# A change to a kernel

A Trainium2 kernel in Tile. Each change is traced through the code before it is run; then its result is given, and at the end why.

## The inputs

From the reference program:

~~~python
D_MODEL = 1024
BATCH = 1
SEQ = 256
DEPTH = 2
ATTN_HEADS = 8
ATTN_HEAD_DIM = 128
ATTN_WIDTH = ATTN_HEADS * ATTN_HEAD_DIM
MOBA_BLOCK = 256
MOBA_TOPK = 3
MOBA_QUERY_BLOCK = 32
SSM_HEADS = 16
SSM_HEAD_DIM = 64
SSM_WIDTH = SSM_HEADS * SSM_HEAD_DIM
SSM_GROUPS = 2
SSM_STATE = 128
SSM_CONV = 4
SSM_CHUNK = 128
SSM_CONV_CH = SSM_WIDTH + 2 * SSM_GROUPS * SSM_STATE
SGU_GROUPS = 8
SGU_GROUP_DIM = 128
SGU_WIDTH = SGU_GROUPS * SGU_GROUP_DIM
SGU_CHUNK = 128
N_BRANCHES = 3
FFN_HIDDEN = 2816
NORM_EPS = 1e-6
IN_SIZES = (ATTN_WIDTH, ATTN_WIDTH, ATTN_WIDTH, SSM_WIDTH, SSM_CONV_CH, SSM_HEADS,
            SGU_WIDTH, SGU_WIDTH, N_BRANCHES * D_MODEL)
IN_COLS = sum(IN_SIZES)
kernel_name = "hybrid_moba_ssd_gmlp_macaron_block"
F32 = jnp.float32
_drawn_inputs = setup_inputs
def setup_inputs(seed: int = 0) -> dict:
    key = jax.random.key(seed)
    ks = jax.random.split(key, 32)
    L = DEPTH
    def nrm(k, shape, scale):
        return jax.random.normal(k, shape, F32) * scale
    def gain(k, shape):
        return 1.0 + 0.05 * jax.random.normal(k, shape, F32)
    dt0 = jnp.exp(jax.random.uniform(ks[9], (L, SSM_HEADS), F32)
                  * (jnp.log(0.1) - jnp.log(0.001)) + jnp.log(0.001))
    return {
        "x": jax.random.normal(ks[0], (BATCH, SEQ, D_MODEL), F32),
        "ffn1_pre_g": gain(ks[1], (L, D_MODEL)),
        "ffn1_w_gu": nrm(ks[2], (L, D_MODEL, 2 * FFN_HIDDEN), D_MODEL ** -0.5),
        "ffn1_w_down": nrm(ks[3], (L, FFN_HIDDEN, D_MODEL), FFN_HIDDEN ** -0.5),
        "ffn1_post_g": gain(ks[4], (L, D_MODEL)),
        "mix_pre_g": gain(ks[5], (L, D_MODEL)),
        "w_in": nrm(ks[6], (L, D_MODEL, IN_COLS), D_MODEL ** -0.5),
        "conv_w": nrm(ks[7], (L, SSM_CONV, SSM_CONV_CH), SSM_CONV ** -0.5),
        "conv_b": nrm(ks[8], (L, SSM_CONV_CH), 0.02),
        "dt_bias": dt0 + jnp.log(-jnp.expm1(-dt0)),
        "a_log": jnp.log(jax.random.uniform(ks[10], (L, SSM_HEADS), F32, 1.0, 16.0)),
        "d_skip": gain(ks[11], (L, SSM_HEADS)),
        "ssm_norm_g": gain(ks[12], (L, SSM_WIDTH)),
        "sgu_ln_g": gain(ks[13], (L, SGU_WIDTH)),
        "sgu_ln_b": nrm(ks[14], (L, SGU_WIDTH), 0.02),
        "sgu_w": nrm(ks[15], (L, SGU_GROUPS, SGU_CHUNK, SGU_CHUNK), SGU_CHUNK ** -0.5),
        "sgu_b": gain(ks[16], (L, SGU_GROUPS, SGU_CHUNK)),
        "p_attn": nrm(ks[17], (L, ATTN_WIDTH, D_MODEL), ATTN_WIDTH ** -0.5),
        "p_ssm": nrm(ks[18], (L, SSM_WIDTH, D_MODEL), SSM_WIDTH ** -0.5),
        "p_sgu": nrm(ks[19], (L, SGU_WIDTH, D_MODEL), SGU_WIDTH ** -0.5),
        "w_out": nrm(ks[20], (L, D_MODEL, D_MODEL), D_MODEL ** -0.5),
        "mix_post_g": gain(ks[21], (L, D_MODEL)),
        "ffn2_pre_g": gain(ks[22], (L, D_MODEL)),
        "ffn2_w_gu": nrm(ks[23], (L, D_MODEL, 2 * FFN_HIDDEN), D_MODEL ** -0.5),
        "ffn2_w_down": nrm(ks[24], (L, FFN_HIDDEN, D_MODEL), FFN_HIDDEN ** -0.5),
        "ffn2_post_g": gain(ks[25], (L, D_MODEL)),
    }
def setup_inputs(seed=0):
    import zlib
    import numpy as np
    out = dict(_drawn_inputs(seed))
    spreads = {}
    factors = {'conv_b': 2.718, 'sgu_ln_g': 3.265, 'sgu_ln_b': 8.0}
    for name, (base, spread) in spreads.items():
        noise = np.random.default_rng([zlib.crc32(name.encode()), seed]).standard_normal(out[name].shape)
        drawn = base * np.exp(spread * noise) if base else spread * noise
        out[name] = __import__('jax').numpy.asarray(drawn.astype(out[name].dtype))
    for name, factor in factors.items():
        out[name] = (out[name] * factor).astype(out[name].dtype)
    return out
~~~

## The kernel

This version passes the check below.

~~~python
from contextlib import ExitStack
import numpy as np
import concourse.bass as bass
import concourse.tile as tile
from concourse import mybir
from concourse._compat import with_exitstack
F32 = mybir.dt.float32
BF16 = mybir.dt.bfloat16
F32R = mybir.dt.float32r
AF = mybir.ActivationFunctionType
ALU = mybir.AluOpType
AX = mybir.AxisListType
P = 128
L = 2
S = 256
NT = S // P
D = 1024
KD = D // P
FF = 2816
KF = FF // P
NH = 8
HD = 128
SH = 16
SP = 64
SG = 2
CT = 12
EPS = 1e-6
NEG = -1e30
C_GELU = 0.7978845608028654
A_GELU = 0.044715
FCH = [512] * 5 + [256]
C_ID, C_TRI, C_MASK, C_D0, C_D1, C_N = 0, 128, 256, 384, 512, 768
G_F1, G_MX, G_F2, G_SSM, G_CW, G_CB, G_SB, G_N = 0, 8, 16, 24, 32, 80, 92, 100
RAW, SPLIT, HOLD, LEAD, NEAR = 4, 10, 6, 2, 3
B4, B2 = 19, 6
@with_exitstack
def trunk(ctx, tc, a):
    nc = tc.nc
    V, A, G, T = nc.vector, nc.scalar, nc.gpsimd, nc.tensor
    cst = ctx.enter_context(tc.tile_pool(name="cst", bufs=1))
    ring = ctx.enter_context(tc.tile_pool(name="ring", bufs=1))
    big = ctx.enter_context(tc.tile_pool(name="big", bufs=1))
    sm = ctx.enter_context(tc.tile_pool(name="sm", bufs=2))
    psum = ctx.enter_context(tc.tile_pool(name="psum", bufs=1, space=bass.MemoryType.PSUM))
    ctx.enter_context(tc.manual_schedule())
    def b4(name, shape=(P, 1024), dt=F32):
        return big.tile(list(shape), dt, name=name, tag="b4", bufs=B4)
    def b2(name, shape=(P, 512), dt=F32):
        return big.tile(list(shape), dt, name=name, tag="b2", bufs=B2)
    def acc(name):
        return psum.tile([P, 512], F32, name=name, tag="acc", bufs=6)
    def accs(name):
        slots = {}
        def dst(key, t):
            if (key, t) not in slots:
                slots[key, t] = acc(name)
            return slots[key, t]
        return slots, dst
    def tr(name):
        return psum.tile([P, 512], F32, name=name, tag="tr", bufs=2)
    def small(name, n, dt=F32, bufs=2):
        return sm.tile([P, n], dt, name=name, tag=name, bufs=bufs)
    con = cst.tile([P, C_N], F32, name="con")
    par = cst.tile([P, L, G_N], F32, name="par")
    h = [cst.tile([P, D], F32, name=f"h{t}") for t in range(NT)]
    nc.scalar.dma_start(con, a["con"])
    nc.scalar.dma_start(par, a["par"].rearrange("l p g -> p l g"))
    for t in range(NT):
        nc.sync.dma_start(h[t], a["x"][t * P:(t + 1) * P, :])
    ident, tri, mask = (con[:, o:o + P] for o in (C_ID, C_TRI, C_MASK))
    alibi = [con[:, C_D0:C_D1], con[:, C_D1:C_N]]
    hpar = cst.tile([P, L, 3, SH], F32, name="hpar")
    nc.gpsimd.dma_start(hpar, bass.AP(tensor=a["hpar"].tensor, offset=a["hpar"].offset,
                                      ap=[[0, P], [1, L * 3 * SH]]))
    ones = cst.tile([P, P], F32, name="ones")
    G.memset(ones, 1.0)
    nhalf = cst.tile([P, 1], F32, name="nhalf")
    G.memset(nhalf, -0.5)
    trir = cst.tile([P, P], F32R, name="trir")
    def row(name, l, width=D):
        t = b4(f"row_{name}{l}")
        src = a[name]
        nc.gpsimd.dma_start(t[:, :width], bass.AP(tensor=src.tensor, offset=src.offset + l * width,
                                                  ap=[[0, P], [1, width]]))
        return t
    tasks = []
    def spawn(g, wait=0):
        e = [g, wait, False]
        tasks.append(e)
        return e
    def step(e):
        try:
            e[1] = next(e[0]) or 0
        except StopIteration:
            e[2] = True
            tasks.remove(e)
    def tick():
        for e in list(tasks):
            if e[2]:
                continue
            if e[1] > 0:
                e[1] -= 1
            else:
                step(e)
    def finish(*es):
        for e in es:
            while not e[2]:
                step(e)
    blocks = []
    for l in range(L):
        for n in range(44):
            blocks.append(a["gu1"][l, n])
        for n in range(KF):
            blocks.append(a["dn1"][l, n])
        for n in range(84 + 32):
            blocks.append(a["mix"][l, n])
        for n in range(44):
            blocks.append(a["gu2"][l, n])
        for n in range(KF):
            blocks.append(a["dn2"][l, n])
    NB = len(blocks)
    raws, parts = {}, {}
    todo = []
    def load(i):
        if i < NB:
            raws[i] = ring.tile([P, 1024], F32, name="raw", tag="raw", bufs=RAW)
            nc.sync.dma_start(raws[i], blocks[i])
    def split(i):
        if i >= NB:
            return
        hi = ring.tile([P, 1024], F32R, name="whi", tag="whi", bufs=SPLIT)
        lo = ring.tile([P, 1024], F32R, name="wlo", tag="wlo", bufs=SPLIT)
        w = raws.pop(i)
        A.copy(hi, w)
        V.tensor_tensor(lo, w, hi.bitcast(F32), op=ALU.subtract)
        parts[i] = (hi, lo)
        load(i + RAW)
    def done(i):
        del parts[i]
        todo.append(i + SPLIT)
    def need(i):
        while i not in parts:
            split(todo.pop(0))
    lead = [0]
    chains = [0]
    def pump():
        tick()
        if todo and (chains[0] == 0 or todo[0] - lead[0] <= NEAR):
            split(todo.pop(0))
    pos = [0]
    def unit(i, t, items, xh, xl, dst):
        hi, lo = parts[i]
        for k, off, n, key, first, last in items:
            o = dst(key, t)[:, :n]
            T.matmul(o, xh(k, t), hi[:, off:off + n], start=first, stop=False)
            T.matmul(o, xh(k, t), lo[:, off:off + n], start=False, stop=False)
            T.matmul(o, xl(k, t), hi[:, off:off + n], start=False, stop=last)
    def gemm(items, xh, xl, dst, head=0, tail=0, on_done=None):
        n = len(items)
        i0 = pos[0]
        pos[0] += n
        order = [(j, t, items[j]) for j in range(head, n - tail) for t in range(NT)]
        def by_tile(lo, hi):
            keys = sorted({it[3] for j in range(lo, hi) for it in items[j]})
            out = []
            for t in range(NT):
                if t == 0:
                    out += [(j, t, [it for it in items[j] if it[3] == key]) for key in keys for j in range(lo, hi)]
                else:
                    out += [(j, t, items[j]) for j in range(lo, hi)]
            return [p for p in out if p[2]]
        order = by_tile(0, head) + order + by_tile(n - tail, n)
        final = {j: n_ for n_, (j, _, _) in enumerate(order)}
        for n_, (j, t, part) in enumerate(order):
            need(i0 + j)
            lead[0] = max(lead[0], i0 + j)
            unit(i0 + j, t, part, xh, xl, dst)
            if final[j] == n_:
                done(i0 + j)
            if on_done is not None:
                for it in part:
                    if it[5]:
                        on_done(it[3], t)
            pump()
    def chunk(key, kt=KD, n=512):
        per = 1024 // n
        return [[(b * per + j, j * n, n, key, b * per + j == 0, b * per + j == kt - 1) for j in range(per)]
                for b in range(kt // per)]
    def rsqrt(ss, name, scale, eps=EPS, coef=1.0):
        ss = list(ss)
        v = small(name + "v", 1)
        G.tensor_scalar(v, ss[0], scale / coef ** 2, eps / coef ** 2, op0=ALU.mult, op1=ALU.add)
        if len(ss) > 1:
            G.tensor_scalar(v, ss[1], scale / coef ** 2, v, op0=ALU.mult, op1=ALU.add)
        r = small(name, 1, bufs=4)
        G.tensor_tensor(r, v, nhalf, op=ALU.pow)
        return r
    def sumsq(src, name):
        ss = small(name, 1, bufs=6)
        junk = b2("junk", (P, src.shape[-1]), BF16)
        A.activation(junk, src, AF.Square, accum_out=ss)
        return ss
    def to_parts(src, hi, lo, gcol=None, scale=None):
        for q in range(2):
            ps = tr("xtr")
            for j in range(4):
                k = q * 4 + j
                T.transpose(ps[:, j * P:(j + 1) * P], src[:, k * P:(k + 1) * P], ident)
            if gcol is None:
                o_h, o_l = (x[:, q * 4:q * 4 + 4, :] for x in (hi, lo))
                p3 = ps.rearrange("p (k t) -> p k t", k=4)
                if scale is None:
                    A.copy(o_h, p3)
                    V.tensor_tensor(o_l, p3, o_h.bitcast(F32), op=ALU.subtract)
                else:
                    A.activation(o_h, p3, AF.Copy, scale=scale)
                    V.scalar_tensor_tensor(o_l, p3, scale, o_h.bitcast(F32), op0=ALU.mult, op1=ALU.subtract)
            else:
                o_h, o_l = (x[:, q * 4:q * 4 + 4, :] for x in (hi, lo))
                xg = b2("xg", (P, 4, P))
                V.tensor_tensor(xg, ps.rearrange("p (k t) -> p k t", k=4),
                                gcol[:, q * 4:q * 4 + 4, None].to_broadcast([P, 4, P]), op=ALU.mult)
                A.copy(o_h, xg)
                V.tensor_tensor(o_l, xg, o_h.bitcast(F32), op=ALU.subtract)
            yield 0
    class XT:
        def __init__(self, name):
            self.hi, self.lo = {}, {}
            self.name = name
        def new(self, t):
            self.hi[t] = b4(f"{self.name}h{t}", (P, KD, P), F32R)
            self.lo[t] = b4(f"{self.name}l{t}", (P, KD, P), F32R)
            return self.hi[t], self.lo[t]
        def h(self, k, t):
            return self.hi[t][:, k, :]
        def l(self, k, t):
            return self.lo[t][:, k, :]
    def pre(t, x, r2, gcol):
        yield from to_parts(h[t], *x.new(t), gcol=gcol)
        yield 1
        r2[t] = rsqrt([sumsq(h[t], "s2")], "r2", 1.0 / D)
    class After:
        def __init__(self, slots, nxt):
            self.slots, self.nxt, self.ready, self.tasks = slots, nxt, set(), {}
        def __call__(self, key, t):
            self.ready.add((key, t))
            if t not in self.tasks:
                self.tasks[t] = spawn(self.run(t, *self.nxt))
        def run(self, t, grow, coef, x, r2, gcol, out):
            ss, pg = [], []
            for q in range(2):
                while (q, t) not in self.ready:
                    yield 0
                ss.append(sumsq(self.slots[q, t], "s1"))
                g = b2("pg")
                V.tensor_tensor(g, self.slots[q, t], grow[:, q * 512:q * 512 + 512], op=ALU.mult)
                pg.append(g)
                if q == 1:
                    chains[0] += 1
            r = rsqrt(ss, "r1", 1.0 / D, coef=coef)
            for q in range(2):
                c = slice(q * 512, q * 512 + 512)
                V.scalar_tensor_tensor(h[t][:, c], pg[q], r, h[t][:, c], op0=ALU.mult, op1=ALU.add)
                if out is not None:
                    nc.sync.dma_start(out[t * P:(t + 1) * P, c], h[t][:, c])
            if out is None:
                yield LEAD
                yield from to_parts(h[t], *x.new(t), gcol=gcol)
            chains[0] -= 1
            if out is None:
                yield 1
                r2[t] = rsqrt([sumsq(h[t], "s2")], "r2", 1.0 / D)
    def ffn(x, r2, nxt):
        hT = {}
        es = {}
        def evac(c, t, g, u, w):
            s = b2("silu")
            A.activation(s[:, :w], g[:, :w], AF.Silu, scale=r2[t])
            while u() is None:
                yield 0
            hh = b2("hh")
            V.scalar_tensor_tensor(hh[:, :w], u()[:, :w], r2[t], s[:, :w], op0=ALU.mult, op1=ALU.mult)
            yield 2
            n = w // P
            pt = tr("htr")
            for j in range(n):
                T.transpose(pt[:, j * P:(j + 1) * P], hh[:, j * P:(j + 1) * P], ident)
            if c not in hT:
                hT[c] = (b4("hTh", (P, NT, 4, P), F32R), b4("hTl", (P, NT, 4, P), F32R))
            hi, lo = (z[:, t, :n, :] for z in hT[c])
            p3 = pt[:, :w].rearrange("p (k t) -> p k t", k=n)
            A.copy(hi, p3)
            V.tensor_tensor(lo, p3, hi.bitcast(F32), op=ALU.subtract)
        def gated(c, w):
            slots, dst = accs("gu")
            full = {}
            def on_done(key, t):
                if key == 0:
                    es[c, t] = spawn(evac(c, t, slots[0, t], lambda: full.get(t), w))
                else:
                    full[t] = slots[1, t]
            gemm(chunk(0, n=w) + chunk(1, n=w), x.h, x.l, dst, head=HOLD if c == 0 else 0, on_done=on_done)
        for c, w in enumerate(FCH):
            gated(c, w)
        items = [[(k, 512 * j, 512, j, k == 0, k == KF - 1) for j in range(2)] for k in range(KF)]
        def hx(i):
            def get(k, t):
                finish(es[k // 4, t])
                return hT[k // 4][i][:, t, k % 4, :]
            return get
        slots, dst = accs("dn")
        after = After(slots, nxt)
        gemm(items, hx(0), hx(1), dst, tail=HOLD, on_done=after)
        return after.tasks
    def mixer(l, x, r2, nxt):
        pl = par[:, l, :]
        def project(name, head=0, nch=1):
            slots, dst = accs(name)
            items = []
            for c in range(nch):
                items += chunk(c)
            gemm(items, x.h, x.l, dst, head=head)
            return [[slots[c, t] for t in range(NT)] for c in range(nch)]
        halfr, rq = {}, {}
        def factors():
            for t in range(NT):
                halfr[t] = small("halfr", 1, bufs=4)
                G.tensor_scalar(halfr[t], r2[t], 0.5, 0.0, op0=ALU.mult, op1=ALU.add)
                rq[t] = small("rq", 1, bufs=4)
                G.tensor_scalar(rq[t], r2[t], float(HD) ** -0.5, 0.0, op0=ALU.mult, op1=ALU.add)
        def tokens(ps, scales, name):
            out = []
            for t in range(NT):
                o = b2(name)
                A.activation(o, ps[t], AF.Copy, scale=scales[t])
                out.append(o)
            return out
        def transposed(toks, place, eng):
            for t in range(NT):
                ps = tr("ctr")
                for j in range(4):
                    T.transpose(ps[:, j * P:(j + 1) * P], toks[t][:, j * P:(j + 1) * P], ident)
                p3 = ps.rearrange("p (k t) -> p k t", k=4)
                if eng == "a":
                    A.copy(place(t), p3)
                else:
                    V.tensor_copy(place(t), p3)
                yield 0
        xs = {}
        bc = {}
        st = {}
        def conv(c, ps):
            toks = tokens(ps, r2, "xtok")
            xpad = b4("xpad", (P, 4, 260))
            G.memset(xpad[:, :, 0:3], 0.0)
            yield 2
            yield from transposed(toks, lambda t: xpad[:, :, 3 + t * P:3 + (t + 1) * P], "a")
            o = b4("conv", (P, 4, S))
            w = lambda j, k: pl[:, G_CW + 4 * (4 * c + j) + k:G_CW + 4 * (4 * c + j) + k + 1]
            for j in range(4):
                ct = 4 * c + j
                A.activation(o[:, j, :], xpad[:, j, 3:3 + S], AF.Identity, scale=w(j, 3),
                             bias=pl[:, G_CB + ct:G_CB + ct + 1])
            for jj in (0, 2):
                for k in range(3):
                    for j in (jj, jj + 1):
                        V.scalar_tensor_tensor(o[:, j, :], xpad[:, j, k:k + S], w(j, k), o[:, j, :],
                                               op0=ALU.mult, op1=ALU.add)
                yield 1
            oT = b4("convs", (P, 4, S))
            A.activation(oT, o, AF.Silu)
            yield 5
            if c < 2:
                for t in range(NT):
                    if t not in xs:
                        xs[t] = b4(f"xs{t}")
                    pt = tr("xstr")
                    for j in range(4):
                        T.transpose(pt[:, j * P:(j + 1) * P], oT[:, j, t * P:(t + 1) * P], ident)
                    A.copy(xs[t][:, 512 * c:512 * c + 512], pt)
                    yield 0
            else:
                bc["T"] = oT
                pt = tr("btr")
                for g in range(SG):
                    T.transpose(pt[:, g * P:(g + 1) * P], oT[:, g, 0:P], ident)
                bc["b"] = b2("btok", (P, SG * P))
                A.copy(bc["b"], pt[:, :SG * P])
        def dt_project():
            raw = small("dtraw", KD * SH, bufs=1)
            nc.gpsimd.dma_start(raw, a["wdt"][l])
            hi, lo = small("dthi", KD * SH, F32R, 1), small("dtlo", KD * SH, F32R, 1)
            V.tensor_copy(hi, raw)
            V.tensor_tensor(lo, raw, hi.bitcast(F32), op=ALU.subtract)
            return hi, lo
        def dt_task(wdt):
            hi, lo = wdt
            ps = tr("dtps")
            for t in range(NT):
                o = ps[:, t * SH:(t + 1) * SH]
                for k in range(KD):
                    c = slice(k * SH, (k + 1) * SH)
                    T.matmul(o, x.h(k, t), hi[:, c], start=k == 0, stop=False)
                    T.matmul(o, x.h(k, t), lo[:, c], start=False, stop=False)
                    T.matmul(o, x.l(k, t), hi[:, c], start=False, stop=k == KD - 1)
            n = NT * SH
            v = small("dtv", n)
            for t in range(NT):
                V.scalar_tensor_tensor(v[:, t * SH:(t + 1) * SH], ps[:, t * SH:(t + 1) * SH], r2[t],
                                       hpar[:, l, 0, :], op0=ALU.mult, op1=ALU.add)
            av = small("dtav", n)
            V.scalar_tensor_tensor(av, v, -1.0, v, op0=ALU.mult, op1=ALU.max)
            e = small("dte", n)
            A.activation(e, av, AF.Exp, scale=-1.0)
            den = small("dtden", n)
            V.tensor_scalar(den, e, 2.0, None, op0=ALU.add)
            V.reciprocal(den, den)
            z = small("dtz", n)
            V.tensor_tensor(z, e, den, op=ALU.mult)
            z2 = small("dtz2", n)
            V.tensor_tensor(z2, z, z, op=ALU.mult)
            p = small("dtp", n)
            V.tensor_scalar(p, z2, 1.0 / 17, None, op0=ALU.mult)
            yield 0
            for m in (15, 13, 11, 9, 7, 5, 3):
                V.scalar_tensor_tensor(p, p, 1.0 / m, z2, op0=ALU.add, op1=ALU.mult)
            V.scalar_tensor_tensor(p, p, 1.0, z, op0=ALU.add, op1=ALU.mult)
            V.tensor_scalar(v, v, 0.0, None, op0=ALU.max)
            dt = small("dt", n)
            V.scalar_tensor_tensor(dt, p, 2.0, v, op0=ALU.mult, op1=ALU.add)
            ea = small("ea", SH)
            A.activation(ea, hpar[:, l, 1, :], AF.Exp)
            dta = small("dta", n)
            d3 = lambda q: q.rearrange("p (t h) -> p t h", t=NT)
            V.scalar_tensor_tensor(d3(dta), d3(dt), -1.0, ea[:, None, :].to_broadcast([P, NT, SH]),
                                   op0=ALU.mult, op1=ALU.mult)
            dh, dl = small("dtah", n, F32R), small("dtal", n, F32R)
            V.tensor_copy(dh, dta)
            V.tensor_tensor(dl, dta, dh.bitcast(F32), op=ALU.subtract)
            yield 3
            pa = tr("acs")
            T.matmul(pa[:, 0:n], tri, dta, start=True, stop=True)
            T.matmul(pa[:, n:n + SH], ones, dta[:, 0:SH], start=True, stop=True)
            nacs = small("nacs", n)
            V.tensor_scalar(nacs, pa[:, 0:n], -1.0, None, op0=ALU.mult)
            eac = small("eac", SH)
            A.activation(eac, pa[:, SH:n], AF.Exp)
            dec = small("dec", SH)
            V.tensor_tensor(dec, pa[:, n:n + SH], nacs[:, 0:SH], op=ALU.add)
            A.activation(dec, dec, AF.Exp)
            V.tensor_tensor(dec, dec, dt[:, 0:SH], op=ALU.mult)
            st.update(dt=dt, dh=dh, dl=dl, nacs=nacs, eac=eac, dec=dec)
        zs = {}
        def z_evac(c, ps):
            for t in range(NT):
                if t not in zs:
                    zs[t] = b4(f"zs{t}")
                A.activation(zs[t][:, 512 * c:512 * c + 512], ps[t], AF.Silu,
                             scale=r2[t])
            yield 0
        h3 = lambda q, n=SH: q.rearrange("p (h e) -> p h e", h=n)
        def ssd(ysx, rs):
            bT = lambda g, t: bc["T"][:, g, t * P:(t + 1) * P]
            cT = lambda g, t: bc["T"][:, 2 + g, t * P:(t + 1) * P]
            xdt = {}
            for t in range(NT):
                xdt[t] = b4(f"xdt{t}")
                G.tensor_tensor(h3(xdt[t]), h3(xs[t]),
                                st["dt"][:, t * SH:(t + 1) * SH, None].to_broadcast([P, SH, SP]), op=ALU.mult)
            xw = b4("xw")
            G.tensor_tensor(h3(xw), h3(xs[0]), st["dec"][:, :, None].to_broadcast([P, SH, SP]), op=ALU.mult)
            pc = tr("cb")
            for t in range(NT):
                for g in range(SG):
                    T.matmul(pc[:, (2 * t + g) * P:(2 * t + g + 1) * P], bT(g, t), cT(g, t), start=True, stop=True)
            cb = b2("cbt")
            A.copy(cb, pc)
            yield 1
            y = {}
            for t in range(NT):
                y[t] = b4(f"y{t}")
                G.tensor_tensor(h3(y[t]), h3(xs[t]), hpar[:, l, 2, :, None].to_broadcast([P, SH, SP]),
                                op=ALU.mult)
            ws = {}
            def weights(t, q):
                pb = tr("seg")
                for j in range(4):
                    c = t * SH + q * 4 + j
                    o = pb[:, j * P:(j + 1) * P]
                    T.matmul(o, st["dh"][:, c:c + 1].to_broadcast([P, P]), trir, start=True, stop=False)
                    T.matmul(o, st["dl"][:, c:c + 1].to_broadcast([P, P]), trir, start=False, stop=True)
                w = b2("ssw", (P, 4, P))
                V.tensor_tensor(w, pb.rearrange("p (h i) -> p h i", h=4),
                                mask[:, None, :].to_broadcast([P, 4, P]), op=ALU.add)
                for j in range(4):
                    c = t * SH + q * 4 + j
                    A.activation(w[:, j, :], w[:, j, :], AF.Exp, bias=st["nacs"][:, c:c + 1])
                cc = 2 * t + q // 2
                V.tensor_tensor(w, w, cb[:, None, cc * P:(cc + 1) * P].to_broadcast([P, 4, P]), op=ALU.mult)
                ws[t, q] = w
            state = b4("state")
            for t in range(NT):
                for g in range(SG):
                    weights(t, 2 * g)
                    yield 1
                    weights(t, 2 * g + 1)
                    if t == 0:
                        pst = tr("state")
                        T.matmul(pst, bc["b"][:, g * P:(g + 1) * P], xw[:, 512 * g:512 * g + 512],
                                 start=True, stop=True)
                        A.copy(state[:, 512 * g:512 * g + 512], pst)
                    yield 3
                    c = slice(512 * g, 512 * g + 512)
                    py = tr("yd")
                    for q in (2 * g, 2 * g + 1):
                        for j in range(4):
                            hh = q * 4 + j
                            T.matmul(py[:, (hh - 8 * g) * SP:(hh - 8 * g + 1) * SP], ws[t, q][:, j, :],
                                     xdt[t][:, hh * SP:(hh + 1) * SP], start=True, stop=True)
                        ws.pop((t, q))
                    V.tensor_tensor(y[t][:, c], py, y[t][:, c], op=ALU.add)
                    if t == 1:
                        po = tr("yo")
                        T.matmul(po, cT(g, 1), state[:, c], start=True, stop=True)
                        tmp = b2("yo")
                        V.tensor_tensor(h3(tmp, 8), h3(po, 8),
                                        st["eac"][:, 8 * g:8 * g + 8, None].to_broadcast([P, 8, SP]), op=ALU.mult)
                        V.tensor_tensor(y[t][:, c], y[t][:, c], tmp, op=ALU.add)
                    V.tensor_tensor(y[t][:, c], y[t][:, c], zs[t][:, c], op=ALU.mult)
                rs[t] = rsqrt([sumsq(y[t], "sy")], "rs", 1.0 / D, coef=0.5)
                yield 3
                yield from to_parts(y[t], *ysx.new(t), gcol=pl[:, G_SSM:G_SSM + 8])
        qk = {}
        def qk_evac(which, c, ps):
            toks = tokens(ps, rq if which == "q" else r2, "qtok")
            o = b4(f"{which}T", (P, 4, S))
            qk[which, c] = o
            yield 2
            yield from transposed(toks, lambda t: o[:, :, t * P:(t + 1) * P], "v")
        vv = {}
        def v_evac(c, ps):
            for t in range(NT):
                if t not in vv:
                    vv[t] = b4(f"v{t}")
                A.activation(vv[t][:, 512 * c:512 * c + 512], ps[t], AF.Copy, scale=r2[t])
            yield 0
        def attention(yax):
            for t in range(NT):
                n = (t + 1) * P
                per = 512 // n
                sc = {}
                mx = small("mx", NH)
                for g in range(2):
                    sc[g] = b4("sc", (P, 4, n))
                    for u in range(0, 4, per):
                        ps = tr("qk")
                        for j in range(per):
                            hh = u + j
                            T.matmul(ps[:, j * n:(j + 1) * n], qk["q", g][:, hh, t * P:(t + 1) * P],
                                     qk["k", g][:, hh, 0:n], start=True, stop=True)
                        for j in range(per):
                            hh = u + j
                            V.scalar_tensor_tensor(sc[g][:, hh, :], alibi[t], 2.0 ** -(4 * g + hh + 1),
                                                   ps[:, j * n:(j + 1) * n], op0=ALU.mult, op1=ALU.add)
                        yield 0
                    V.reduce_max(mx[:, 4 * g:4 * g + 4], sc[g], axis=AX.X)
                nmx = small("nmx", NH)
                V.tensor_scalar(nmx, mx, -1.0, None, op0=ALU.mult)
                den = small("den", NH)
                for g in range(2):
                    for j in range(4):
                        c = slice(4 * g + j, 4 * g + j + 1)
                        A.activation(sc[g][:, j, :], sc[g][:, j, :], AF.Exp, bias=nmx[:, c], accum_out=den[:, c])
                    yield 0
                rden = small("rden", NH)
                V.reciprocal(rden, den)
                ya = b4("ya")
                for g in range(2):
                    yield 1
                    pts = {}
                    for k in range(t + 1):
                        pt = tr("ptr")
                        for j in range(4):
                            T.transpose(pt[:, j * P:(j + 1) * P], sc[g][:, j, k * P:(k + 1) * P], ident)
                        pts[k] = b2("pT", (P, 4, P))
                        A.copy(pts[k], pt.rearrange("p (h q) -> p h q", h=4))
                        yield 0
                    yield 1
                    po = tr("pv")
                    for j in range(4):
                        hh = 4 * g + j
                        for k in range(t + 1):
                            T.matmul(po[:, j * P:(j + 1) * P], pts[k][:, j, :], vv[k][:, hh * HD:(hh + 1) * HD],
                                     start=k == 0, stop=k == t)
                    V.tensor_tensor(h3(ya[:, 512 * g:512 * g + 512], 4), h3(po, 4),
                                    rden[:, 4 * g:4 * g + 4, None].to_broadcast([P, 4, HD]), op=ALU.mult)
                yield 2
                yield from to_parts(ya, *yax.new(t))
        uu, vg = {}, {}
        def gelu_evac(store, name, c, ps):
            for t in range(NT):
                if t not in store:
                    store[t] = b4(f"{name}{t}")
                p1 = ps[t]
                xx = b2("gx")
                A.activation(xx, p1, AF.Copy, scale=r2[t])
                x2 = b2("gx2")
                A.activation(x2, p1, AF.Square, scale=r2[t])
                V.scalar_tensor_tensor(x2, x2, 1.0 / A_GELU, xx, op0=ALU.add, op1=ALU.mult)
                A.activation(x2, x2, AF.Tanh, scale=C_GELU * A_GELU)
                V.scalar_tensor_tensor(store[t][:, 512 * c:512 * c + 512], x2, 1.0, xx, op0=ALU.add, op1=ALU.mult)
                yield 0
        def sgu(ycx):
            lng, lnb = row("sgu_ln_g", l), row("sgu_ln_b", l)
            ws = b4("wsp", (P, 8, P))
            nc.gpsimd.dma_start(ws, a["sgw"][l].rearrange("g j i -> j g i"))
            G.tensor_tensor(ws, ws, tri[:, None, :].to_broadcast([P, 8, P]), op=ALU.mult)
            for t in range(NT):
                bs = small("bs", 12)
                for q in range(2):
                    V.bn_stats(bs[:, 6 * q:6 * q + 6], vg[t][:, 512 * q:512 * q + 512])
                mv = small("mv", 2)
                V.bn_aggr(mv, bs)
                rv = rsqrt([mv[:, 1:2]], "rv", 1.0, eps=4 * EPS)
                V.scalar_tensor_tensor(vg[t], vg[t], mv[:, 0:1], lng, op0=ALU.subtract, op1=ALU.mult)
                V.scalar_tensor_tensor(vg[t], vg[t], rv, lnb, op0=ALU.mult, op1=ALU.add)
                yield 3
                for q in range(2):
                    ps = tr("sv")
                    for j in range(4):
                        g = 4 * q + j
                        T.matmul(ps[:, j * P:(j + 1) * P], ws[:, g, :], vg[t][:, g * P:(g + 1) * P],
                                 start=True, stop=True)
                    for j in range(4):
                        g = 4 * q + j
                        o = uu[t][:, g * P:(g + 1) * P]
                        V.scalar_tensor_tensor(o, ps[:, j * P:(j + 1) * P], pl[:, G_SB + g:G_SB + g + 1], o,
                                               op0=ALU.add, op1=ALU.mult)
                    yield 0
                yield 2
                yield from to_parts(uu[t], *ycx.new(t), scale=0.5)
        merged = {}
        def gate_evac(store, c, ps, rs):
            for t in range(NT):
                g = b2("gate")
                A.activation(g, ps[t], AF.Tanh, scale=halfr[t])
                V.tensor_scalar(g, g, 1.0, 0.5 if rs is None else rs[t], op0=ALU.add, op1=ALU.mult)
                store[c, t] = g
            yield 0
        def merge(t, slots, ready, store, first, then=None):
            if first:
                merged[t] = b4(f"merged{t}")
            for c in range(2):
                while (c, t) not in ready:
                    yield 0
                o = merged[t][:, 512 * c:512 * c + 512]
                p1 = slots[c, t]
                if first:
                    V.tensor_tensor(o, p1, store[c, t], op=ALU.mult)
                else:
                    g = store[c, t]
                    V.tensor_tensor(g, p1, g, op=ALU.mult)
                    V.tensor_tensor(o, o, g, op=ALU.add)
            yield 0
            if then is not None:
                yield 2
                yield from to_parts(merged[t], *then.new(t))
        def branch(bx, rs, need, first=False, then=None):
            store = {}
            es = []
            for c in range(2):
                [ps] = project("gate")
                es.append(spawn(gate_evac(store, c, ps, rs)))
            finish(*need)
            finish(*es)
            slots, dst = accs("br")
            ready, out = set(), {}
            def on_done(key, t):
                ready.add((key, t))
                if t not in out:
                    out[t] = spawn(merge(t, slots, ready, store, first, then))
            gemm(chunk(0) + chunk(1), bx.h, bx.l, dst, tail=8 if then is not None else 0, on_done=on_done)
            return out
        wdt = dt_project()
        ysx, yax, ycx, mx = XT("ys"), XT("ya"), XT("yc"), XT("mg")
        rs = {}
        cv = []
        for c, ps in enumerate(project("xbc", head=HOLD, nch=2)):
            cv.append(spawn(conv(c, ps)))
        factors()
        cv.append(spawn(conv(2, project("xbc")[0])))
        ze = [spawn(z_evac(c, project("z")[0])) for c in range(2)]
        finish(*cv)
        dte = spawn(dt_task(wdt))
        at = [spawn(qk_evac("q", 0, project("q")[0]))]
        finish(dte, *ze)
        ss = spawn(ssd(ysx, rs))
        at.append(spawn(qk_evac("q", 1, project("q")[0])))
        for c in range(2):
            at.append(spawn(qk_evac("k", c, project("k")[0])))
        for c in range(2):
            at.append(spawn(v_evac(c, project("v")[0])))
        finish(ss)
        finish(*at)
        att = spawn(attention(yax))
        gl = []
        for c in range(2):
            gl.append(spawn(gelu_evac(vg, "vg", c, project("vg")[0])))
        for c in range(2):
            gl.append(spawn(gelu_evac(uu, "u", c, project("u")[0])))
        b0 = branch(ysx, rs, [ss, *gl], first=True)
        sg = spawn(sgu(ycx))
        b1 = branch(yax, None, [att, *b0.values()])
        b2_ = branch(ycx, None, [sg, *b1.values()], then=mx)
        ready = set()
        def mh(k, t):
            if t not in ready:
                finish(b2_[t])
                ready.add(t)
            return mx.h(k, t)
        slots, dst = accs("wo")
        after = After(slots, nxt)
        gemm(chunk(0) + chunk(1), mh, mx.l, dst, head=8, on_done=after)
        return after.tasks
    for i in range(RAW):
        load(i)
    x, r2 = XT("x"), {}
    first = [spawn(pre(t, x, r2, par[:, 0, G_F1:G_F1 + 8])) for t in range(NT)]
    for _ in range(2):
        step(first[0])
    for i in range(3):
        split(i)
    for _ in range(2):
        step(first[1])
    for i in range(3, SPLIT):
        split(i)
    finish(*first)
    V.tensor_copy(trir, tri)
    for l in range(L):
        def stage(name, coef, gpre, l=l):
            nx, nr = XT("x"), {}
            return nx, nr, (row(name, l), coef, nx, nr, gpre, a["out"] if gpre is None else None)
        nx, nr, nxt = stage("ffn1_post_g", 0.5, par[:, l, G_MX:G_MX + 8])
        tail = ffn(x, r2, nxt)
        x, r2 = guarded(nx, gate_on(tail, finish)), nr
        nx, nr, nxt = stage("mix_post_g", 1.0, par[:, l, G_F2:G_F2 + 8])
        tail = mixer(l, x, r2, nxt)
        x, r2 = guarded(nx, gate_on(tail, finish)), nr
        last = l == L - 1
        nx, nr, nxt = stage("ffn2_post_g", 0.5, None if last else par[:, l + 1, G_F1:G_F1 + 8])
        tail = ffn(x, r2, nxt)
        if last:
            finish(*tail.values())
        else:
            x, r2 = guarded(nx, gate_on(tail, finish)), nr
def gate_on(tail, finish):
    seen = set()
    def wait(t):
        if t not in seen:
            finish(tail[t])
            seen.add(t)
    return wait
class guarded:
    def __init__(self, x, wait):
        self.x, self.wait = x, wait
    def h(self, k, t):
        self.wait(t)
        return self.x.h(k, t)
    def l(self, k, t):
        return self.x.l(k, t)
def _chunks(w, n=512):
    lay, k, cols = w.shape
    per = 1024 // n
    v = w.reshape(lay, k // (per * P), per, P, cols // n, n).transpose(0, 4, 1, 3, 2, 5)
    return v.reshape(lay, cols // n, k // (per * P), P, 1024)
def _gated(w):
    parts = []
    c0 = 0
    for n in FCH:
        for half in (0, FF):
            parts.append(_chunks(w[:, :, half + c0:half + c0 + n], n)[:, 0])
        c0 += n
    return np.ascontiguousarray(np.concatenate(parts, axis=1))
def _constants():
    i = np.arange(P)
    con = np.zeros((P, C_N), np.float32)
    con[:, C_ID:C_ID + P] = np.eye(P)
    con[:, C_TRI:C_TRI + P] = i[:, None] <= i[None, :]
    con[:, C_MASK:C_MASK + P] = np.where(i[:, None] <= i[None, :], 0.0, NEG)
    for o, t in ((C_D0, 0), (C_D1, 1)):
        q, k = t * P + i[:, None], np.arange((t + 1) * P)[None, :]
        con[:, o:o + (t + 1) * P] = np.where(k <= q, k - q, NEG)
    return con
def _arrays(i):
    f = {k: np.ascontiguousarray(v, dtype=np.float32) for k, v in i.items()}
    w = f["w_in"]
    cut = np.cumsum([0, 1024, 1024, 1024, 1024, 1536, 16, 1024, 1024, 1024, 1024, 1024])
    q, k, v, z, xbc, dt, u, vg, g0, g1, g2 = (w[:, :, s:e] for s, e in zip(cut[:-1], cut[1:]))
    order = [xbc, z, q, k, v, vg, u, g1, f["p_ssm"], g0, f["p_attn"], g2, f["p_sgu"], f["w_out"]]
    mix = [_chunks(m).reshape(L, -1, P, 1024) for m in order]
    col = lambda m: m.reshape(L, -1, P).transpose(0, 2, 1)
    par = np.concatenate(
        [col(f["ffn1_pre_g"]), col(f["mix_pre_g"]), col(f["ffn2_pre_g"]), col(f["ssm_norm_g"]),
         f["conv_w"].reshape(L, 4, CT, P).transpose(0, 3, 2, 1).reshape(L, P, 48),
         col(f["conv_b"]), f["sgu_b"].transpose(0, 2, 1)], axis=2)
    return {
        "x": f["x"].reshape(S, D),
        "con": _constants(),
        "par": par,
        "hpar": np.stack([f["dt_bias"], f["a_log"], f["d_skip"]], axis=1),
        "gu1": _gated(f["ffn1_w_gu"]),
        "dn1": f["ffn1_w_down"].reshape(L, KF, P, D),
        "gu2": _gated(f["ffn2_w_gu"]),
        "dn2": f["ffn2_w_down"].reshape(L, KF, P, D),
        "mix": np.concatenate(mix, axis=1),
        "wdt": dt.reshape(L, KD, P, SH).transpose(0, 2, 1, 3).reshape(L, P, KD * SH),
        "sgw": f["sgu_w"].transpose(0, 1, 3, 2),
        "ffn1_post_g": f["ffn1_post_g"],
        "mix_post_g": f["mix_post_g"],
        "ffn2_post_g": f["ffn2_post_g"],
        "sgu_ln_g": f["sgu_ln_g"],
        "sgu_ln_b": f["sgu_ln_b"],
    }
def kernel(**inputs):
    import concourse.bacc as _bacc
    from concourse.bass_utils import run_bass_kernel_spmd as _run
    nc = _bacc.Bacc("TRN2", target_bir_lowering=False, num_devices=1)
    arrays, a = {}, {}
    for name, v in _arrays(inputs).items():
        v = np.ascontiguousarray(v)
        arrays[f"in_{name}"] = v
        a[name] = nc.dram_tensor(f"in_{name}", v.shape, mybir.dt.from_np(v.dtype), kind="ExternalInput").ap()
    a["out"] = nc.dram_tensor("out_0", (S, D), F32, kind="ExternalOutput").ap()
    with tile.TileContext(nc) as tc:
        trunk(tc, a)
    r = _run(nc, [arrays], core_ids=[0])
    return r.results[0]["out_0"].reshape(1, S, D)
~~~

## The check

Each version is built for the chip and then run in the instruction-level simulator with its race detector on. The run must end, and the outputs must be finite and agree with the reference within bounds. A version can fail by a data race, a semaphore race, a deadlock, NaN or inf, wrong values, a read of memory that it has not written, or a refusal by the build. The simulator fills memory that was never written with NaN and refuses most reads of bytes that still belong to an earlier tile. Tile gives a tile its slot at its first write; tiles of one tag take their slots in the order in which the code first writes them, while other ready work may be reordered; a deadlock over slots is found when the kernel is built.

## Change 1, to the kernel above

~~~diff
--- before.py
+++ after.py
@@ -80,7 +80,7 @@
     def row(name, l, width=D):
         t = b4(f"row_{name}{l}")
         src = a[name]
-        nc.gpsimd.dma_start(t[:, :width], bass.AP(tensor=src.tensor, offset=src.offset + l * width,
+        nc.sync.dma_start(t[:, :width], bass.AP(tensor=src.tensor, offset=src.offset + l * width,
                                                   ap=[[0, P], [1, width]]))
         return t
     tasks = []
@@ -280,7 +280,7 @@
                 yield 0
             hh = b2("hh")
             V.scalar_tensor_tensor(hh[:, :w], u()[:, :w], r2[t], s[:, :w], op0=ALU.mult, op1=ALU.mult)
-            yield 2
+            yield 3
             n = w // P
             pt = tr("htr")
             for j in range(n):
@@ -312,6 +312,22 @@
         after = After(slots, nxt)
         gemm(items, hx(0), hx(1), dst, tail=HOLD, on_done=after)
         return after.tasks
+    def dt_weights(l):
+        raw = small("dtraw", KD * SH, bufs=1)
+        nc.sync.dma_start(raw, a["wdt"][l])
+        yield 20
+        hi, lo = small("dthi", KD * SH, F32R, 1), small("dtlo", KD * SH, F32R, 1)
+        V.tensor_copy(hi, raw)
+        V.tensor_tensor(lo, raw, hi.bitcast(F32), op=ALU.subtract)
+        wdt[l] = hi, lo
+    wdt = {}
+    def spatial_weights(l):
+        ws = b4("wsp", (P, 8, P))
+        nc.sync.dma_start(ws, a["sgw"][l].rearrange("g j i -> j g i"))
+        yield 10
+        G.tensor_tensor(ws, ws, tri[:, None, :].to_broadcast([P, 8, P]), op=ALU.mult)
+        wsp[l] = ws
+    wsp = {}
     def mixer(l, x, r2, nxt):
         pl = par[:, l, :]
         def project(name, head=0, nch=1):
@@ -386,13 +402,6 @@
                     T.transpose(pt[:, g * P:(g + 1) * P], oT[:, g, 0:P], ident)
                 bc["b"] = b2("btok", (P, SG * P))
                 A.copy(bc["b"], pt[:, :SG * P])
-        def dt_project():
-            raw = small("dtraw", KD * SH, bufs=1)
-            nc.gpsimd.dma_start(raw, a["wdt"][l])
-            hi, lo = small("dthi", KD * SH, F32R, 1), small("dtlo", KD * SH, F32R, 1)
-            V.tensor_copy(hi, raw)
-            V.tensor_tensor(lo, raw, hi.bitcast(F32), op=ALU.subtract)
-            return hi, lo
         def dt_task(wdt):
             hi, lo = wdt
             ps = tr("dtps")
@@ -612,9 +621,7 @@
                 yield 0
         def sgu(ycx):
             lng, lnb = row("sgu_ln_g", l), row("sgu_ln_b", l)
-            ws = b4("wsp", (P, 8, P))
-            nc.gpsimd.dma_start(ws, a["sgw"][l].rearrange("g j i -> j g i"))
-            G.tensor_tensor(ws, ws, tri[:, None, :].to_broadcast([P, 8, P]), op=ALU.mult)
+            ws = wsp[l]
             for t in range(NT):
                 bs = small("bs", 12)
                 for q in range(2):
@@ -681,7 +688,6 @@
                     out[t] = spawn(merge(t, slots, ready, store, first, then))
             gemm(chunk(0) + chunk(1), bx.h, bx.l, dst, tail=8 if then is not None else 0, on_done=on_done)
             return out
-        wdt = dt_project()
         ysx, yax, ycx, mx = XT("ys"), XT("ya"), XT("yc"), XT("mg")
         rs = {}
         cv = []
@@ -691,7 +697,7 @@
         cv.append(spawn(conv(2, project("xbc")[0])))
         ze = [spawn(z_evac(c, project("z")[0])) for c in range(2)]
         finish(*cv)
-        dte = spawn(dt_task(wdt))
+        dte = spawn(dt_task(wdt[l]))
         at = [spawn(qk_evac("q", 0, project("q")[0]))]
         finish(dte, *ze)
         ss = spawn(ssd(ysx, rs))
@@ -703,12 +709,15 @@
         finish(ss)
         finish(*at)
         att = spawn(attention(yax))
+        b0 = branch(ysx, rs, [ss], first=True)
         gl = []
         for c in range(2):
             gl.append(spawn(gelu_evac(vg, "vg", c, project("vg")[0])))
         for c in range(2):
             gl.append(spawn(gelu_evac(uu, "u", c, project("u")[0])))
-        b0 = branch(ysx, rs, [ss, *gl], first=True)
+        gw = spawn(spatial_weights(l))
+        finish(*gl)
+        finish(gw)
         sg = spawn(sgu(ycx))
         b1 = branch(yax, None, [att, *b0.values()])
         b2_ = branch(ycx, None, [sg, *b1.values()], then=mx)
@@ -741,7 +750,9 @@
             nx, nr = XT("x"), {}
             return nx, nr, (row(name, l), coef, nx, nr, gpre, a["out"] if gpre is None else None)
         nx, nr, nxt = stage("ffn1_post_g", 0.5, par[:, l, G_MX:G_MX + 8])
+        dtw = spawn(dt_weights(l))
         tail = ffn(x, r2, nxt)
+        finish(dtw)
         x, r2 = guarded(nx, gate_on(tail, finish)), nr
         nx, nr, nxt = stage("mix_post_g", 1.0, par[:, l, G_F2:G_F2 + 8])
         tail = mixer(l, x, r2, nxt)
@@ -796,7 +807,7 @@
     w = f["w_in"]
     cut = np.cumsum([0, 1024, 1024, 1024, 1024, 1536, 16, 1024, 1024, 1024, 1024, 1024])
     q, k, v, z, xbc, dt, u, vg, g0, g1, g2 = (w[:, :, s:e] for s, e in zip(cut[:-1], cut[1:]))
-    order = [xbc, z, q, k, v, vg, u, g1, f["p_ssm"], g0, f["p_attn"], g2, f["p_sgu"], f["w_out"]]
+    order = [xbc, z, q, k, v, g1, f["p_ssm"], vg, u, g0, f["p_attn"], g2, f["p_sgu"], f["w_out"]]
     mix = [_chunks(m).reshape(L, -1, P, 1024) for m in order]
     col = lambda m: m.reshape(L, -1, P).transpose(0, 2, 1)
     par = np.concatenate(
~~~

### Trace

1. The hunks in order.
   - `row` issues its broadcast DMA from `nc.sync` instead of `nc.gpsimd` (b4 tag).
   - `evac` yields 3 instead of 2 before its transposes (b2 `hh`, tr, b4 hT).
   - New generator `dt_weights(l)` fills `wdt[l]` (tags dtraw, dthi, dtlo, one buffer each).
   - New generator `spatial_weights(l)` fills `wsp[l]` (b4).
   - `dt_project` goes; `sgu` takes `ws = wsp[l]`; `dt_task(wdt[l])`.
   - `b0 = branch(...)` moves before vg/u and needs only `[ss]`; `gw` is spawned, then gl and gw are finished.
   - `dtw` is spawned before the first ffn and finished after it.
   - The host `order` of mix blocks changes.

2. Block order. The projections consume xbc (3 chunks), z, q, k, v, then g1 (2 chunks of `branch`), p_ssm, then vg, u, g0, p_attn, g2, p_sgu, w_out. The new list reads `v, g1, f["p_ssm"], vg, u, g0, ...`. It matches item for item; the total stays 116 blocks, so the ffn2 offsets do not move.

3. Names. `wdt` and `wsp` are dicts of `trunk`, assigned before any call of the mixer. With `wdt = dt_project()` removed, `wdt` is no longer local to `mixer`, so `wdt[l]` reaches the dict. `finish(dtw)` precedes `mixer`, so `wdt[l] = hi, lo` has run. `finish(gw)` precedes `spawn(sgu(ycx))`, so `wsp[l]` exists. In `ssd` the name `ws` is a separate local.

4. Do the dicts keep one-buffer tiles occupied into layer 1? `wdt[0]` still holds dthi when layer 1 writes dthi. If Python references held slots, the passing mixer would already overflow: xs 2, bc 1, zs 2, qk 4, vv 2, vg 2, uu 2, x 4, ysx 4, row 1 make 24 against 19, all held in closures. Release therefore follows the accessors. The last reads of dthi(0) are the matmuls of layer 0's `dt_task`, which precede layer 1's writes in the code.

5. DMAs moved to sync. The DMA page of the Trainium skill puts simple loads on SP; only cast, accumulate and indirect work needs GpSimd. All three moved loads are fp32 to fp32. The row repeats only its source (step 0), which that page allows. The sgw view `j g i` has 128 partitions on its leading dim and contiguous 512-byte runs; 64 data descriptors per engine are far below 65,535.
   A sync DMA that waits for a b4 slot now holds back the weight loads behind it. Can that close a cycle? Only if the slot's last accessor comes later in the code than the DMA, that is, if 19 tiles are live at that point. The counts follow.

6. Ticks of `attention` in its new company, tick 1 being the first gate unit. For t=0: sc[0] at 1, sc[1] at 2, pts at 7 and 12, ya first written at 10, finished at 15, yax[0] at 18–19. For t=1: sc[0] at 20–21, sc[1] at 22–23, pts at 28, 29 and 34, 35, ya at 32 and 38, yax[1] at 41–42.
   For b0: gate c0 runs ticks 1–8 and is evacuated at 9; gate c1 runs 9–16 and is evacuated by `finish(*es)`. The branch gemm is 17–32, with key 0 complete at units 23 (t=0) and 24 (t=1), key 1 at 31 and 32. Hence merged[0] is first written at tick 23 and merged[1] at 24.

7. b4 against 19 slots. On entering attention: x 4, row 1, ysx 4, qk 4, vv 2 = 15.
   - Tick 2: two sc, 17. Tick 10: sc[0] is dead, so sc[1] and ya, 17. Tick 18: ya and yax 2, 18.
   - Tick 20: 15 + yax 2 + sc[0] = 18. At tick 22, q0 and k0 have had their last score, so sc[1] makes 17.
   - Tick 23: could merged come while q1 and k1 still live, with ysx also live? Attention is earlier in `tasks`, so its last score is issued first. x 4, row 1, ysx 4, vv 2, yax 2, sc 2 = 15, plus merged[0] is 16; merged[1] makes 17.
   - Tick 32: sc[1], ya, merged 2 and 13 others = 17.
   - Ticks 41–42: ysx and vv are gone; x 4, row 1, merged 2, yax 4, ya 1, vg 2 = 14. Later uu brings, without ya, 15, and wsp 16.

8. sgu peak. x 4, row 1, merged 2, yax 4, vg 2, uu 2, wsp 1, lng and lnb 2 = 18. At `ycx.new(0)` vg[0] has had its last matmul: 17 plus hi and lo = 19, exactly `B4`. The old order had the same set here (ysx was consumed by b0 before sgu there too). At t=1 uu[0], lng, lnb, vg[1] and wsp are dead before ycx[1] is written. It fits without a spare.

9. b2 against 6 slots. Gates now overlap attention. Ticks 9 and 12: 2 gates and one pts. After 16: 4 gates, and pts of t=0 ended at tick 15. `to_parts(ya, ...)` has no gcol, so takes no xg. By tick 28 the c=0 gates were consumed at 23 and 24, leaving 2 gates and 2 pts, 4 in all. The c=1 gates die at 31 and 32. Gelu then takes xx and x2, which end inside one step. Closed below 6.

10. PSUM. The acc tag has 6 banks: gate c0's two are read at tick 9, gate c1's before the branch by `finish(*es)`, the branch uses 4, and merge(1) reads its last at tick 32, before vg's first unit. At unit 41 vg c0 holds two while c1 opens its own, 4 at most. Every `tr` tile is written and read within one step of its task, so interleaving never strands the 2 banks.

11. `yield 3` in evac. With w=512, `hh` is written at ticks 15 and 16, transposed at 19 and 20; the next silu comes at 23. With the 256 chunk after it, silu comes at relative ticks 3 and 4, where the old hh tiles are just ending: at most 4 live. For the final chunk hh is at 7 and 8, transposed at 11 and 12, ticks 3 and 4 of the down gemm; k=20 needs it far later, and `finish(es[k // 4, t])` forces it regardless. The hT pair of c=5 is written after x's last matmul, so 12 hT and a row stay small.

12. Removed dependencies. b0 no longer needs gl, and it reads nothing of vg or uu. It needs rs, set inside ssd, finished before. `finish(*gl)` still stands before sgu. `yield 20` and `yield 10` are only spacing: Tile orders the DMA against `V.tensor_copy(hi, raw)` and the `G.tensor_tensor` on ws, and both operands of that last op lie in SBUF, legal for GpSimd.

13. No fault was found. The riskiest new access is merged written beside attention's t=1 tiles with ysx alive; the count of 17 closes it, since q and k end one task earlier in tick 23. The tightest point is the unchanged 19 at ycx[0]. The remaining doubt is a miscounted slot, which would be a deadlock at build. The forecast is a pass.

Verdict before the run: it passes the check (chance of passing: 90 in 100).

### Result

The version passed the check.

## Why change 1 passed

A near version deadlocked:

~~~text
DeadlockException: Deadlock detected!
Tile raw_3382 (needed by I-3383, InstDMACopy from kernel.py::127) is waiting for a slot of tag 'raw' (without tag= or offset=, a tile's tag is its name) of pool 'ring' (bufs=4); all of that tag's slots are held by raw_3271, raw_3297, raw_3315, raw_3339.
Tile yal0_3363 (needed by I-3370, InstTensorTensor from kernel.py::214) is waiting for a slot of tag 'b4' of pool 'big' (bufs=19); all of that tag's slots are held by kT_2717, kT_2860, qT_2418, qT_2589, row_mix_post_g0_1646, v0_3018, v1_3020, vg0_3238, vg1_3259, wsp_3129, xh0_1585, xh1_1674, xl0_1586, xl1_1675, yah0_3362, ysh0_2737, ysh1_3059, ysl0_2738, ysl1_3060.
[cut]
~~~

From that version to this one:

~~~diff
--- before.py
+++ after.py
@@ -710,5 +710,5 @@
         finish(*at)
         att = spawn(attention(yax))
-        gw = spawn(spatial_weights(l))
+        b0 = branch(ysx, rs, [ss], first=True)
         gl = []
         for c in range(2):
@@ -716,5 +716,6 @@
         for c in range(2):
             gl.append(spawn(gelu_evac(uu, "u", c, project("u")[0])))
-        b0 = branch(ysx, rs, [ss, *gl], first=True)
+        gw = spawn(spatial_weights(l))
+        finish(*gl)
         finish(gw)
         sg = spawn(sgu(ycx))
@@ -807,5 +808,5 @@
     cut = np.cumsum([0, 1024, 1024, 1024, 1024, 1536, 16, 1024, 1024, 1024, 1024, 1024])
     q, k, v, z, xbc, dt, u, vg, g0, g1, g2 = (w[:, :, s:e] for s, e in zip(cut[:-1], cut[1:]))
-    order = [xbc, z, q, k, v, vg, u, g1, f["p_ssm"], g0, f["p_attn"], g2, f["p_sgu"], f["w_out"]]
+    order = [xbc, z, q, k, v, g1, f["p_ssm"], vg, u, g0, f["p_attn"], g2, f["p_sgu"], f["w_out"]]
     mix = [_chunks(m).reshape(L, -1, P, 1024) for m in order]
     col = lambda m: m.reshape(L, -1, P).transpose(0, 2, 1)
~~~

The likeliest break was the `b4` budget of 19 while `attention` runs. The rule is in the code (`B4`) and the check: a tile takes its slot at first write, so that write needs a slot whose last readers can run without waiting behind it.

On entry 15 are live: x 4, row 1, ysx 4, qk 4, vv 2. The near version spawned `gw = spawn(spatial_weights(l))` and the vg/u projections before `b0`, so vg0, vg1 and wsp joined: 18. `yah0` made 19, and the message names exactly those 19 holders, with `yal0` as a twentieth. The first score pair (q and k of group 0) is freed by t=1 scores, coded after `yal0` and in need of the two `tr` banks that ya's transposes hold until the stuck subtract and the q=1 subtract queued behind it on VectorE have read them; ysx by `b0`, vg and wsp by `sgu`, both later too. The `raw` wait is likely the same block, as splits queue on VectorE behind the stuck subtract.

Here `b0 = branch(ysx, rs, [ss], first=True)` comes first and `gw` follows the u projection. At `yal0` only ya, yah0 and yal0 join the 15: 18. `merged` arrives at ticks 23 and 24, after the last score matmul: 17 at most.

In the starting kernel vg was also early, but wsp was first written inside `sgu`, after `b0`. That left 15 + vg 2 + yax 2 = 19 once ya's transposes had run.

On a chip. No chip run of this version is shown, and a pass in the simulator leaves that open.

The trace in hindsight. The forecast was right. Step 7 decided it: the counts of 18 at ticks 18 and 20, and 17 at tick 24, come out the same on recount, and the one at tick 18 sits at the very tile, `yal0`, where the near version stopped. No step that the forecast rests on is false; step 12 calls `yield 10` spacing, but `finish(gw)` steps straight past it, which is harmless. Step 8's 19 at `ycx.new(0)` also recounts, and the pass confirms that it fits with no spare. Step 4's inference that a slot follows its accessors rather than Python references is supported by the message: xs, zs and the SSM work tiles are absent from the holders although closures still name some of them. Step 13's open doubt about a miscounted slot is settled by the build finding no deadlock. No step rested on left-out lines.

To carry over. When a load is hoisted or phases of a kernel with a fixed-slot tag are reordered, list every tile of that tag that is live at each first write in the overlapping task, and check that the reader freeing a slot is coded before the write that needs it, or, like ya's second transposes here, can run ahead of that write because nothing it needs waits behind it.
